# Startup loads and warm-up matmuls, the row-scale broadcast, and the last FFN's output, final norm and store

A Trainium2 kernel in Tile, reviewed for correctness before it was run.

## The reference

~~~python
import math
import jax, jax.numpy as jnp
from jax import lax
import numpy as np
D_MODEL = 1024
BATCH = 1
SEQ = 256
DEPTH = 2
D_FF = 2816
A_CHUNK = 128
A_GROUPS = 4
A_GROUP_DIM = 128
A_WIDTH = A_GROUPS * A_GROUP_DIM
B_WINDOW = 128
B_Q_HEADS = 8
B_KV_HEADS = 2
B_HEAD_DIM = 64
B_Q_PER_KV = B_Q_HEADS // B_KV_HEADS
B_WIDTH = B_Q_HEADS * B_HEAD_DIM
B_KV_WIDTH = B_KV_HEADS * B_HEAD_DIM
C_CHUNK = 128
C_HEADS = 4
C_QK_DIM = 128
C_V_DIM = 256
C_QK_WIDTH = C_HEADS * C_QK_DIM
C_V_WIDTH = C_HEADS * C_V_DIM
SPLIT_SIZES = (A_WIDTH, A_WIDTH,
               B_WIDTH, B_KV_WIDTH, B_KV_WIDTH,
               C_QK_WIDTH, C_QK_WIDTH, C_V_WIDTH, C_V_WIDTH,
               3 * D_MODEL)
IN_WIDTH = sum(SPLIT_SIZES)
NORM_EPS = 1e-6
GN_EPS = 1e-5
kernel_name = "hybrid_gmlp_swa_retention_macaron"
def rmsnorm(x, g):
    xf = x.astype(jnp.float32)
    y = xf * lax.rsqrt(jnp.mean(xf * xf, axis=-1, keepdims=True) + NORM_EPS)
    return (y * g.astype(jnp.float32)).astype(x.dtype)
def swiglu(h, w_in, w_out):
    a, b = jnp.split(h @ w_in, 2, axis=-1)
    return (jax.nn.silu(a) * b) @ w_out
def gmlp_spatial(z, v_norm, w_s, b_s):
    bsz, t_len, _ = z.shape
    u, v = jnp.split(z, 2, axis=-1)
    v = rmsnorm(v, v_norm)
    vc = v.reshape(bsz, t_len // A_CHUNK, A_CHUNK, A_GROUPS, A_GROUP_DIM)
    causal = jnp.tril(jnp.ones((A_CHUNK, A_CHUNK), dtype=bool))
    w = jnp.where(causal[None], w_s, jnp.zeros_like(w_s))
    s = jnp.einsum('gts,bcsgd->bctgd', w, vc) + b_s.T[None, None, :, :, None]
    return u * s.reshape(bsz, t_len, A_WIDTH)
def swa_attention(q, k, v, sinks):
    bsz, t_len, _ = q.shape
    n = t_len // B_WINDOW
    W = B_WINDOW
    qb = q.reshape(bsz, n, W, B_KV_HEADS, B_Q_PER_KV, B_HEAD_DIM)
    kb = k.reshape(bsz, n, W, B_KV_HEADS, B_HEAD_DIM)
    vb = v.reshape(bsz, n, W, B_KV_HEADS, B_HEAD_DIM)
    pad = ((0, 0), (1, 0), (0, 0), (0, 0), (0, 0))
    kk = jnp.concatenate([jnp.pad(kb, pad)[:, :-1], kb], axis=2)
    vv = jnp.concatenate([jnp.pad(vb, pad)[:, :-1], vb], axis=2)
    scores = jnp.einsum('bnqhgd,bnkhd->bnhgqk', qb, kk).astype(jnp.float32)
    scores = scores * (1.0 / math.sqrt(B_HEAD_DIM))
    qpos = jnp.arange(W)[:, None] + W
    kpos = jnp.arange(2 * W)[None, :]
    dist = (qpos - kpos).astype(jnp.float32)
    valid = (dist >= 0) & (dist < W)
    block_valid = valid[None] & ((jnp.arange(n) > 0)[:, None, None] | (kpos >= W)[None])
    slopes = jnp.exp2(-8.0 / B_Q_HEADS * (jnp.arange(B_Q_HEADS, dtype=jnp.float32) + 1.0))
    alibi = -slopes.reshape(B_KV_HEADS, B_Q_PER_KV)[:, :, None, None] * dist
    scores = jnp.where(block_valid[None, :, None, None], scores + alibi[None, None], -jnp.inf)
    sink = sinks.astype(jnp.float32).reshape(B_KV_HEADS, B_Q_PER_KV)[None, None, :, :, None, None]
    m = jnp.maximum(jnp.max(scores, axis=-1, keepdims=True), sink)
    p = jnp.exp(scores - m)
    probs = p / (jnp.sum(p, axis=-1, keepdims=True) + jnp.exp(sink - m))
    out = jnp.einsum('bnhgqk,bnkhd->bnqhgd', probs.astype(v.dtype), vv)
    return out.reshape(bsz, t_len, B_WIDTH)
def retention(q, k, v, g, gn_gain):
    bsz, t_len, _ = q.shape
    n = t_len // C_CHUNK
    dt = q.dtype
    log_gamma = jnp.log(1.0 - jnp.exp2(-5.0 - jnp.arange(C_HEADS, dtype=jnp.float32)))
    qc = q.reshape(bsz, n, C_CHUNK, C_HEADS, C_QK_DIM)
    kc = k.reshape(bsz, n, C_CHUNK, C_HEADS, C_QK_DIM) * (C_QK_DIM ** -0.5)
    vc = v.reshape(bsz, n, C_CHUNK, C_HEADS, C_V_DIM)
    idx = jnp.arange(C_CHUNK, dtype=jnp.float32)
    dist = idx[:, None] - idx[None, :]
    decay = jnp.where(dist[None] >= 0, jnp.exp(log_gamma[:, None, None] * jnp.maximum(dist, 0.0)[None]), 0.0)
    scores = jnp.einsum('bnthd,bnshd->bnhts', qc, kc) * decay.astype(dt)[None, None]
    inner = jnp.einsum('bnhts,bnshe->bnthe', scores, vc)
    k_w = jnp.exp(log_gamma[None, :] * (C_CHUNK - 1.0 - idx)[:, None]).astype(dt)
    kv = jnp.einsum('bnshd,bnshe->nbhde', kc * k_w[None, None, :, :, None], vc)
    chunk_decay = jnp.exp(log_gamma * C_CHUNK).astype(dt)[None, :, None, None]
    def step(state, kv_i):
        return chunk_decay * state + kv_i, state
    init = jnp.zeros((bsz, C_HEADS, C_QK_DIM, C_V_DIM), dtype=kv.dtype)
    _, s_prev = lax.scan(step, init, kv)
    q_w = jnp.exp(log_gamma[None, :] * (idx + 1.0)[:, None]).astype(dt)
    cross = jnp.einsum('bnthd,nbhde->bnthe', qc * q_w[None, None, :, :, None], s_prev)
    o = (inner + cross).astype(jnp.float32)
    mu = jnp.mean(o, axis=-1, keepdims=True)
    var = jnp.mean(jnp.square(o - mu), axis=-1, keepdims=True)
    o = ((o - mu) * lax.rsqrt(var + GN_EPS)).reshape(bsz, t_len, C_V_WIDTH)
    o = (o * gn_gain.astype(jnp.float32)).astype(dt)
    return o * jax.nn.silu(g)
def hybrid_layer(x, ffn1_norm, ffn1_w_in, ffn1_w_out, mix_norm, w_in, b_gate,
                 gmlp_v_norm, gmlp_w_s, gmlp_b_s, attn_sinks, ret_gn,
                 w_branch_a, w_branch_b, w_branch_c, w_out,
                 ffn2_norm, ffn2_w_in, ffn2_w_out):
    x = x + 0.5 * swiglu(rmsnorm(x, ffn1_norm), ffn1_w_in, ffn1_w_out)
    h = rmsnorm(x, mix_norm)
    p = h @ w_in
    cuts = list(np.cumsum(SPLIT_SIZES)[:-1])
    a_u, a_v, b_q, b_k, b_v, c_q, c_k, c_v, c_g, gate_pre = jnp.split(p, cuts, axis=-1)
    y_a = gmlp_spatial(jax.nn.gelu(jnp.concatenate([a_u, a_v], axis=-1)),
                       gmlp_v_norm, gmlp_w_s, gmlp_b_s) @ w_branch_a
    y_b = swa_attention(b_q, b_k, b_v, attn_sinks) @ w_branch_b
    y_c = retention(c_q, c_k, c_v, c_g, ret_gn) @ w_branch_c
    g_a, g_b, g_c = jnp.split(jax.nn.sigmoid(gate_pre + b_gate), 3, axis=-1)
    merged = g_a * y_a + g_b * y_b + g_c * y_c
    x = x + merged @ w_out
    x = x + 0.5 * swiglu(rmsnorm(x, ffn2_norm), ffn2_w_in, ffn2_w_out)
    return x
def setup_inputs(seed: int = 0) -> dict:
    key = jax.random.key(seed)
    ks = jax.random.split(key, 24)
    L, D, F = DEPTH, D_MODEL, D_FF
    f32 = jnp.float32
    def nrm(k, shape, fan_in):
        return jax.random.normal(k, shape, f32) * (fan_in ** -0.5)
    def gain(k, shape):
        return 1.0 + 0.02 * jax.random.normal(k, shape, f32)
    return {
        "x": jax.random.normal(ks[0], (BATCH, SEQ, D), f32),
        "ffn1_norm": gain(ks[1], (L, D)),
        "ffn1_w_in": nrm(ks[2], (L, D, 2 * F), D),
        "ffn1_w_out": nrm(ks[3], (L, F, D), F),
        "mix_norm": gain(ks[4], (L, D)),
        "w_in": nrm(ks[5], (L, D, IN_WIDTH), D),
        "b_gate": 0.02 * jax.random.normal(ks[6], (L, 3 * D), f32),
        "gmlp_v_norm": gain(ks[7], (L, A_WIDTH)),
        "gmlp_w_s": nrm(ks[8], (L, A_GROUPS, A_CHUNK, A_CHUNK), A_CHUNK),
        "gmlp_b_s": 1.0 + 0.02 * jax.random.normal(ks[9], (L, A_GROUPS, A_CHUNK), f32),
        "attn_sinks": 0.5 * jax.random.normal(ks[10], (L, B_Q_HEADS), f32),
        "ret_gn": gain(ks[11], (L, C_V_WIDTH)),
        "w_branch_a": nrm(ks[12], (L, A_WIDTH, D), A_WIDTH),
        "w_branch_b": nrm(ks[13], (L, B_WIDTH, D), B_WIDTH),
        "w_branch_c": nrm(ks[14], (L, C_V_WIDTH, D), C_V_WIDTH),
        "w_out": nrm(ks[15], (L, D, D), D),
        "ffn2_norm": gain(ks[16], (L, D)),
        "ffn2_w_in": nrm(ks[17], (L, D, 2 * F), D),
        "ffn2_w_out": nrm(ks[18], (L, F, D), F),
        "final_norm": gain(ks[19], (D,)),
    }
def reference(x, ffn1_norm, ffn1_w_in, ffn1_w_out, mix_norm, w_in, b_gate,
              gmlp_v_norm, gmlp_w_s, gmlp_b_s, attn_sinks, ret_gn,
              w_branch_a, w_branch_b, w_branch_c, w_out,
              ffn2_norm, ffn2_w_in, ffn2_w_out, final_norm):
    for l in range(DEPTH):
        x = hybrid_layer(x, ffn1_norm[l], ffn1_w_in[l], ffn1_w_out[l], mix_norm[l],
                         w_in[l], b_gate[l], gmlp_v_norm[l], gmlp_w_s[l], gmlp_b_s[l],
                         attn_sinks[l], ret_gn[l], w_branch_a[l], w_branch_b[l],
                         w_branch_c[l], w_out[l], ffn2_norm[l], ffn2_w_in[l], ffn2_w_out[l])
    return rmsnorm(x, final_norm)
_first_inputs = setup_inputs
def setup_inputs(seed=0):
    import zlib
    import numpy as np
    out = dict(_first_inputs(seed))
    spreads = {}
    factors = {'ffn1_norm': 3.946,
     'b_gate': 8.0,
     'gmlp_v_norm': 8.0,
     'gmlp_b_s': 6.391,
     'attn_sinks': 3.105,
     'ret_gn': 7.107,
     'ffn2_norm': 5.617,
     'final_norm': 2.845}
    for name, (base, spread) in spreads.items():
        noise = np.random.default_rng([zlib.crc32(name.encode()), seed]).standard_normal(out[name].shape)
        drawn = base * np.exp(spread * noise) if base else spread * noise
        out[name] = __import__('jax').numpy.asarray(drawn.astype(out[name].dtype))
    for name, factor in factors.items():
        out[name] = (out[name] * factor).astype(out[name].dtype)
    return out
_narrow_inputs = setup_inputs
def setup_inputs(seed=0):
    out = dict(_narrow_inputs(seed))
    wider = {'gmlp_v_norm': 5.91,
     'gmlp_b_s': 5.13,
     'attn_sinks': 4.95,
     'ret_gn': 5.2,
     'final_norm': 3.19}
    for name, times in wider.items():
        mean = out[name].mean()
        out[name] = (mean + times * (out[name] - mean)).astype(out[name].dtype)
    return out
_drawn_inputs = setup_inputs
def setup_inputs(seed=0):
    import zlib
    import numpy as np
    out = dict(_drawn_inputs(seed))
    spreads = {}
    factors = {}
    for name, (base, spread) in spreads.items():
        noise = np.random.default_rng([zlib.crc32(name.encode()), seed]).standard_normal(out[name].shape)
        drawn = base * np.exp(spread * noise) if base else spread * noise
        out[name] = __import__('jax').numpy.asarray(drawn.astype(out[name].dtype))
    for name, factor in factors.items():
        out[name] = (out[name] * factor).astype(out[name].dtype)
    return out
~~~

## The kernel before

This version passed the check below.

~~~python
from contextlib import ExitStack
import numpy as np
import concourse.bass as bass
import concourse.tile as tile
from concourse import mybir
from concourse._compat import with_exitstack
F32 = mybir.dt.float32
F32R = mybir.dt.float32r
AF = mybir.ActivationFunctionType
ALU = mybir.AluOpType
AX = mybir.AxisListType
P = 128
D = 1024
T = 256
L = 2
DFF = 2816
KD = D // P
KF = DFF // P
NORM_EPS = 1e-6
GN_EPS = 1e-5
A_U, A_V, B_Q, B_K, B_V = 0, 512, 1024, 1536, 1664
C_Q, C_K, C_V, C_G, GATE = 1792, 2304, 2816, 3840, 4864
UNIT = 1024
CHUNK = 2
NEG = -1.0e30
V_N1, V_NM, V_N2, V_GN, V_LEN = 0, 8, 16, 24, 32
V_ALL = L * V_LEN
V_X = V_NM
K_DIST, K_DEC, K_LEN = 0, 256, 1280
ABREAST = 3
ARRIVE = [
    (None, 0, 1), (0, 0, 768), (None, 1, 2), (0, 768, 1536), (None, 2, 4), (0, 1536, 2048),
    (1, 0, 1024), (None, 4, 8), (1, 1024, 2048),
]
FIRST = {
    0: [(slice(0, 256), ()), (slice(256, 768), (1,)), (slice(768, UNIT), ())],
    1: [(slice(0, 512), (2,)), (slice(512, UNIT), (3,))],
    2: [(slice(0, UNIT), (4,))],
    3: [(slice(0, UNIT), (5, 6, 7))],
}
IDLE = 11
CALM = 4
LAST = [(0, 512), (512, 256), (768, 256)]
@with_exitstack
def trunk(ctx: ExitStack, tc: tile.TileContext, xt, wst, rows, bgs, fin, wsp, consts, out):
    nc = tc.nc
    n_units = wst.shape[0] * CHUNK
    cp = ctx.enter_context(tc.tile_pool(name="cp", bufs=1))
    xp = ctx.enter_context(tc.tile_pool(name="xp", bufs=1))
    rawp = ctx.enter_context(tc.tile_pool(name="rawp", bufs=4))
    wp = ctx.enter_context(tc.tile_pool(name="wp", bufs=4))
    big = ctx.enter_context(tc.tile_pool(name="big", bufs=7))
    side8 = ctx.enter_context(tc.tile_pool(name="side8", bufs=2))
    low = ctx.enter_context(tc.tile_pool(name="low", bufs=6))
    tmp = ctx.enter_context(tc.tile_pool(name="tmp", bufs=2))
    sml = ctx.enter_context(tc.tile_pool(name="sml", bufs=4))
    psa = ctx.enter_context(tc.tile_pool(name="psa", bufs=3, space=bass.MemoryType.PSUM))
    psb = ctx.enter_context(tc.tile_pool(name="psb", bufs=2, space=bass.MemoryType.PSUM))
    def t8(name, shape=(P, 8, T), dt=F32):
        return big.tile(list(shape), dt, tag="t8", name=name)
    def u8(name, shape, dt=F32):
        return side8.tile(list(shape), dt, tag="u8", name=name)
    def t2(name, shape, dt=F32):
        return low.tile(list(shape), dt, tag="t2", name=name)
    def tm(name, shape=(P, 2, T), dt=F32):
        return tmp.tile(list(shape), dt, tag="tm", name=name)
    def ps(name, shape=(P, 512)):
        return psb.tile(list(shape), F32, tag="ps", name=name)
    class Split:
        def __init__(self, name, n, pool=None, take=None):
            self.name, self.tiles, self.take = name, {}, take or t8
            self.per = n if pool else 4
            if pool:
                self.tiles[0] = pool.tile([P, n, 2, T], F32R, tag="xs", name=name)
        def tile(self, k):
            i = k // self.per
            if i not in self.tiles:
                self.tiles[i] = self.take(f"{self.name}{i}", (P, 4, 2, T), F32R)
            return self.tiles[i]
        def both(self, k):
            return self.tile(k)[:, k % self.per]
        def part(self, k, i, n=1):
            k0 = k % self.per
            t = self.tile(k)
            return t[:, k0, i, :] if n == 1 else t[:, k0 : k0 + n, i, :]
        def put(self, k, n, src):
            hi = self.part(k, 0, n)
            nc.scalar.copy(hi, src)
            nc.vector.tensor_tensor(self.part(k, 1, n), src, hi.bitcast(F32), ALU.subtract)
    pin = tc.keep_in_program_order
    side = []
    def start(gen):
        side.append(gen)
    def tick():
        for g in list(side):
            try:
                next(g)
            except StopIteration:
                side.remove(g)
    def finish(gen):
        if gen in side:
            side.remove(gen)
            for _ in gen:
                pass
    state = {"unit": 0, "raw": None, "at": UNIT, "hi": None, "lo": None}
    def unit():
        u = state["unit"]
        if u:
            tick()
        state["unit"] += 1
        if u % CHUNK == 0:
            if u < 2 * CHUNK:
                raw = raws[u // CHUNK]
            else:
                raw = rawp.tile([P, CHUNK, UNIT], F32, tag="raw", name=f"raw{u}")
                step = 1 if u == 2 * CHUNK else CHUNK
                for i in range(0, CHUNK, step):
                    w = wst[u // CHUNK][:, i * UNIT : (i + step) * UNIT]
                    nc.sync.dma_start(raw[:, i : i + step], w.rearrange("p (a b) -> p a b", a=step))
            state["raw"] = raw
        src = state["raw"][:, u % CHUNK, :]
        hi = wp.tile([P, UNIT], F32R, tag="hi", name=f"whi{u}")
        lo = wp.tile([P, UNIT], F32R, tag="lo", name=f"wlo{u}")
        for sl, blocks in FIRST.get(u, [(slice(0, UNIT), ())]):
            h = nc.scalar.copy(hi[:, sl], src[:, sl])
            l = nc.vector.tensor_tensor(lo[:, sl], src[:, sl], hi[:, sl].bitcast(F32), ALU.subtract)
            if u in FIRST:
                pin(h)
                pin(l)
            for c in blocks:
                st.take(c, pin)
        state.update(hi=hi, lo=lo, at=0)
    def weights(width):
        if state["at"] == UNIT:
            unit()
        a = state["at"]
        state["at"] = a + width
        return state["hi"][:, a : a + width], state["lo"][:, a : a + width]
    def mm(o, a, b, start, stop):
        return nc.tensor.matmul(o, a, b, start=start, stop=stop, skip_group_check=True)
    def halves(name, src):
        hi, lo = [t2(f"{name}{i}", (P, 512), F32R) for i in range(2)]
        nc.scalar.copy(hi, src)
        nc.vector.tensor_tensor(lo, src, hi.bitcast(F32), ALU.subtract)
        return hi, lo
    def mm3(o, a, b, start, stop):
        mm(o, a[0], b[0], start, False)
        mm(o, a[0], b[1], False, False)
        mm(o, a[1], b[0], False, stop)
    def feat(name, nk, xs, part=None, regroup=False):
        ac, k0, k1 = part or (psa.tile([P, 2, 2, T], F32, tag="acc", name=name), 0, nk)
        late = []
        done = 0
        for k in range(k0, k1):
            hi, lo = weights(2 * P)
            for c in range(2):
                mm(ac[:, c], hi[:, c * P : (c + 1) * P], xs.both(k), k == 0, False)
                late.append((ac[:, c, 0, :], lo[:, c * P : (c + 1) * P], xs.part(k, 0), False, k == nk - 1))
                done += 1
                if regroup and done < 12:
                    continue
                keep = 1 if regroup and done < 14 else 0
                while len(late) > keep:
                    mm(*late.pop(0))
        return ac
    def join(out_ap, ac):
        nc.scalar.copy(out_ap, ac[:, :, 1, :])
        nc.vector.tensor_tensor(out_ap, ac[:, :, 0, :], out_ap, ALU.add)
    def toks(name, nk, xs, width, apart=0):
        if apart:
            ac = [ps(f"{name}{s}") for s in range(2)]
        else:
            t = psa.tile([P, 2, 512], F32, tag="acc", name=name)
            ac = [t[:, s] for s in range(2)]
        def add(k, s, hi, lo):
            a, b = [xs.part(k, i)[:, s * P : (s + 1) * P] for i in range(2)]
            o = ac[s][:, 0:width]
            mm(o, a, hi, k == 0, False)
            mm(o, b, hi, False, False)
            mm(o, a, lo, False, k == nk - 1)
        for k in range(nk - apart):
            w = weights(width)
            for s in range(2):
                add(k, s, *w)
        ends = [(k, weights(width)) for k in range(nk - apart, nk)]
        for s in range(2):
            for k, w in ends:
                add(k, s, *w)
        return ac
    head = xp.tile([P, V_ALL + KD * T], F32, name="head")
    xT = head[:, V_X : V_X + KD * T].rearrange("p (k t) -> p k t", k=KD)
    def x_at(k):
        return V_X + k * T
    raws = [rawp.tile([P, CHUNK, UNIT], F32, tag="raw", name=f"raw{i}") for i in range(2)]
    for i, a, b in ARRIVE:
        if i is None:
            h0, h1 = x_at(a) if a else 0, x_at(b)
            nc.sync.dma_start(head[:, h0:h1], xt[:, h0:h1])
        else:
            nc.sync.dma_start(raws[i].rearrange("p a b -> p (a b)")[:, a:b], wst[i][:, a:b])
    nc.sync.dma_start(head[:, x_at(KD) :], xt[:, x_at(KD) :])
    still = cp.tile([P, 512], mybir.dt.bfloat16, name="still")
    nc.vector.memset(still, 0.0)
    p = ps("idle")
    for _ in range(IDLE):
        mm(p, still[:, 0:P], still, True, True)
    con = cp.tile([P, K_LEN], F32, name="con")
    ones = cp.tile([P, 1], F32, name="ones")
    nc.vector.memset(ones, 1.0)
    nhalf = cp.tile([P, 2], F32, name="nhalf")
    nc.vector.memset(nhalf, -0.5)
    ident = cp.tile([P, P], F32, name="ident")
    nc.gpsimd.memset(ident, 1.0)
    nc.gpsimd.affine_select(
        ident, ident, pattern=[[-1, P]], compare_op=ALU.is_equal, fill=0.0, base=0, channel_multiplier=1
    )
    keys = cp.tile([P, 2, 2, T], F32R, name="keys")
    zero = tm("zero", (P, 512))
    nc.gpsimd.memset(zero, 0.0)
    for i in range(2):
        nc.vector.tensor_copy(keys[:, i].rearrange("p a b -> p (a b)"), zero)
    def vcol(l, at, c):
        i = l * V_LEN + at + c
        i += KD * T if i >= V_X else 0
        return head[:, i : i + 1]
    class Norm:
        def __init__(self, l, at, name):
            self.l, self.at, self.name = l, at, name
            self.xs = Split(f"xs{name}", KD, xp)
            self.sq = sml.tile([P, 2, T], F32, tag="sq", bufs=1, name=f"sq{name}")
            self.rb = self.rt = None
        def take(self, c, order=lambda i: i):
            g = vcol(self.l, self.at, c)
            hi = self.xs.part(c, 0)
            order(nc.scalar.activation(hi, xT[:, c, :], AF.Copy, scale=g))
            order(
                nc.vector.scalar_tensor_tensor(
                    self.xs.part(c, 1), xT[:, c, :], g, hi.bitcast(F32), ALU.mult, ALU.subtract
                )
            )
        def square(self, c, order=lambda i: i):
            xv = xT[:, c : c + 2, :]
            if c == 0:
                order(nc.scalar.activation(self.sq, xv, AF.Square))
            else:
                s = tm(f"s{self.name}_{c}")
                order(nc.scalar.activation(s, xv, AF.Square))
                order(nc.vector.tensor_tensor(self.sq, self.sq, s, ALU.add))
        def steps(self, wait=1):
            for _ in range(wait):
                yield
            n = self.name
            sq = self.sq[:, 0, :]
            nc.vector.tensor_tensor(sq, sq, self.sq[:, 1, :], ALU.add)
            p = ps(f"ms{n}")
            for s in range(2):
                mm(p[:, s : s + 1], sq[:, s * P : (s + 1) * P], ones, True, True)
            rt = sml.tile([P, 2], F32, tag="rt", name=f"rt{n}")
            nc.vector.tensor_scalar(rt, p[:, 0:2], 1.0 / D, NORM_EPS, ALU.mult, ALU.add)
            nc.gpsimd.tensor_tensor(rt, rt, nhalf, ALU.pow)
            yield
            p2 = ps(f"rb{n}")
            for s in range(2):
                mm(p2[:, s * P : (s + 1) * P], rt[:, s : s + 1].to_broadcast([P, P]), ident, True, True)
            rb = sml.tile([P, T], F32, tag="rb", bufs=2, name=f"rbs{n}")
            nc.vector.tensor_copy(rb, p2[:, 0:T])
            self.rb, self.rt = rb, rt
    def wide(rb):
        return rb[:, None, :].to_broadcast([P, 2, T])
    def abreast(name, nk, xs, count):
        acs = [psa.tile([P, 2, 2, T], F32, tag="acc", name=f"{name}{i}") for i in range(count)]
        order = [(k, ac) for k in range(nk - 2) for ac in acs]
        late = []
        for k, ac in order + [(k, ac) for ac in acs for k in range(nk - 2, nk)]:
            hi, lo = weights(2 * P)
            for c in range(2):
                pin(mm(ac[:, c], hi[:, c * P : (c + 1) * P], xs.both(k), k == 0, False))
                late.append((ac[:, c, 0, :], lo[:, c * P : (c + 1) * P], xs.part(k, 0), False, k == nk - 1))
                if len(late) > 2:
                    pin(mm(*late.pop(0)))
        for i in late:
            pin(mm(*i))
        return acs
    def ffn_in(st, first=1, begin=0):
        n = st.name
        norm = st.steps(first)
        start(norm)
        h = Split(f"h{n}", KF)
        s2 = None
        acs = abreast(f"f{n}", KD, st.xs, begin)
        for f in range(KF):
            if f % 2 == 0:
                s2 = tmp.tile([P, 2, 2, T], F32, tag="s2", name=f"s2{n}{f}")
            ac = acs[f] if f < begin else feat(f"f{n}{f}", KD, st.xs, regroup=f == CALM)
            join(s2[:, f % 2], ac)
            if f % 2 == 0:
                continue
            finish(norm)
            a, b = s2[:, :, 0, :], s2[:, :, 1, :]
            nc.vector.tensor_tensor(a, a, wide(st.rb), ALU.mult)
            nc.scalar.activation(a, a, AF.Silu)
            nc.vector.tensor_tensor(a, a, b, ALU.mult)
            h.put(f - 1, 2, a)
        return h
    def ffn(st, nxt, first=1, begin=0):
        n = st.name
        h = ffn_in(st, first, begin)
        rh = sml.tile([P, T], F32, tag="rh", name=f"rh{n}", bufs=1)
        nc.vector.tensor_scalar(rh, st.rb, 0.5, None, ALU.mult)
        for c in range(0, KD, 2):
            ac = feat(f"o{n}{c}", KF, h)
            t = tm(f"ot{n}{c}")
            join(t, ac)
            nc.vector.tensor_tensor(t, t, wide(rh), ALU.mult)
            nc.vector.tensor_tensor(xT[:, c : c + 2, :], xT[:, c : c + 2, :], t, ALU.add)
            nxt.take(c)
            nxt.take(c + 1)
            nxt.square(c)
    def ffn_last(st):
        gain = cp.tile([P, D], F32, tag="row", name="gain")
        nc.sync.dma_start(gain, fin)
        y = t8("y", (P, 2, D))
        def turn():
            yield
            for s in range(2):
                for q in range(2):
                    yield
                    p = ps(f"xt{s}{q}")
                    for j in range(4):
                        nc.tensor.transpose(
                            p[:, j * P : (j + 1) * P], xT[:, 4 * q + j, s * P : (s + 1) * P], ident
                        )
                    nc.scalar.copy(y[:, s, q * 512 : (q + 1) * 512], p)
        turning = turn()
        start(turning)
        h = ffn_in(st)
        finish(turning)
        rh = sml.tile([P, 2], F32, tag="rs", name="rhl")
        nc.vector.tensor_scalar(rh, st.rt, 0.5, None, ALU.mult)
        ss = sml.tile([P, 2, 4], F32, tag="ss", name="ssl")
        for i, (c0, w) in enumerate(LAST):
            last = i == len(LAST) - 1
            ac = toks(f"ol{i}", KF, h, w, apart=8 if last else 0)
            for s in range(2):
                v, g = y[:, s, c0 : c0 + w], gain[:, c0 : c0 + w]
                z = t2(f"z{i}{s}", (P, w))
                nc.vector.scalar_tensor_tensor(z, ac[s][:, 0:w], rh[:, s : s + 1], v, ALU.mult, ALU.add)
                q = tm(f"ql{i}{s}", (P, w))
                nc.scalar.activation(q, z, AF.Square, accum_out=ss[:, s, i : i + 1])
                nc.vector.tensor_tensor(v, z, g, ALU.mult)
                if i == 1:
                    nc.vector.scalar_tensor_tensor(
                        ss[:, s, 3:4], ss[:, s, 0:1], D * NORM_EPS, ss[:, s, 1:2], ALU.add, ALU.add
                    )
                if last:
                    r = sml.tile([P, 1], F32, tag="fr", name=f"fr{s}")
                    nc.vector.tensor_scalar(r, ss[:, s, 2:3], ss[:, s, 3:4], 1.0 / D, ALU.add, ALU.mult)
                    nc.gpsimd.tensor_tensor(r, r, nhalf[:, 0:1], ALU.pow)
                    nc.scalar.mul(y[:, s, 0:352], y[:, s, 0:352], r)
                    nc.vector.tensor_scalar(y[:, s, 352:D], y[:, s, 352:D], r, None, ALU.mult)
                    (nc.sync if s else nc.scalar).dma_start(out[s * P : (s + 1) * P, :], y[:, s, :])
    def layer_rows(l):
        row = cp.tile([P, 1032], F32, tag="row", name=f"row{l}")
        ws = cp.tile([P, 4, P], F32, tag="ws", name=f"ws{l}")
        if l == 0:
            nc.sync.dma_start(con, consts)
        nc.sync.dma_start(row, rows[l])
        nc.sync.dma_start(ws, wsp[l])
        nc.gpsimd.affine_select(
            ws, ws, pattern=[[0, 4], [1, P]], compare_op=ALU.is_ge, fill=0.0,
            base=0, channel_multiplier=-1,
        )
        return row, ws
    def gate_bias(l, br):
        bg = tmp.tile([P, D], F32, tag="s2", name=f"bg{l}{br}")
        nc.sync.dma_start(bg, bgs[l, br])
        return bg
    def mixer(l, st, nxt):
        xs = st.xs
        row, ws = layer_rows(l)
        vn_row, bs_row, sink = row[:, 0:512], row[:, 512:1024], row[:, 1024:1032]
        norm = st.steps()
        start(norm)
        have = set()
        def scaled(name, nk, dst, scale=None):
            for c in range(0, dst.shape[1], 2):
                d = dst[:, c : c + 2, :]
                join(d, feat(f"{name}{c}", nk, xs))
                finish(norm)
                if scale is None:
                    nc.vector.tensor_tensor(d, d, wide(st.rb), ALU.mult)
                else:
                    nc.vector.scalar_tensor_tensor(d, d, scale, wide(st.rb), ALU.mult, ALU.mult)
                yield c
        qk = t8(f"cqk{l}")
        cq, ck = qk[:, 0:4, :], qk[:, 4:8, :]
        cv = None
        on = None
        def retention():
            nonlocal on
            dec = con[:, K_DEC : K_DEC + 4 * T].rearrange("p (h t) -> p h t", h=4)
            def values(ci, h):
                return [c[:, ci, h * T : (h + 1) * T] for c in cv]
            first = t8(f"sd{l}", (P, 2, 2, 2, T), F32R)
            for i in range(2):
                yield
                p = ps(f"cs{l}{i}", (P, 2, T))
                for j in range(2):
                    mm(p[:, j, :], ck[:, 2 * i + j, 0:P], cq[:, 2 * i + j, :], True, True)
                s = tm(f"sd{l}{i}", (P, 2, T))
                nc.vector.tensor_tensor(s, p, dec[:, 2 * i : 2 * i + 2, :], ALU.mult)
                nc.scalar.copy(first[:, i, 0], s)
                nc.vector.tensor_tensor(first[:, i, 1], s, first[:, i, 0].bitcast(F32), ALU.subtract)
            yield
            p = ps(f"cs{l}2", (P, 4, P))
            for h in range(4):
                mm(p[:, h, :], ck[:, h, P:T], cq[:, h, P:T], True, True)
            s = tm(f"sd{l}2", (P, 4, P))
            nc.vector.tensor_tensor(s, p, dec[:, :, 0:P], ALU.mult)
            second = halves(f"sp{l}", s.rearrange("p h t -> p (h t)"))
            on = t8(f"on{l}", (P, 2, 1024))
            for ci in range(2):
                for i in range(2):
                    yield
                    p = ps(f"co{l}{ci}{i}", (P, 2, T))
                    for j in range(2):
                        h = 2 * i + j
                        a = [first[:, i, x, j, ci * P : (ci + 1) * P] for x in range(2)]
                        mm3(p[:, j, :], a, values(0, h), True, ci == 0)
                        if ci == 1:
                            a = [x[:, h * P : (h + 1) * P] for x in second]
                            mm3(p[:, j, :], a, values(1, h), False, True)
                    o = on[:, ci, 2 * i * T : 2 * (i + 1) * T].rearrange("p (j t) -> p j t", j=2)
                    nc.scalar.copy(o, p)
                    mv = sml.tile([P, 2, 2], F32, tag="mv", name=f"mv{l}{ci}{i}")
                    for j in range(2):
                        stt = sml.tile([P, 6], F32, tag="st", name=f"st{l}{ci}{i}{j}")
                        nc.vector.bn_stats(stt, o[:, j, :])
                        nc.vector.bn_aggr(mv[:, j, :], stt)
                    rs = sml.tile([P, 2], F32, tag="rs", name=f"rs{l}{ci}{i}")
                    nc.vector.tensor_scalar(rs, mv[:, :, 1], GN_EPS, None, ALU.add)
                    nc.gpsimd.tensor_tensor(rs, rs, nhalf, ALU.pow)
                    for j in range(2):
                        nc.vector.tensor_scalar(
                            o[:, j, :], o[:, j, :], mv[:, j, 0:1], rs[:, j : j + 1], ALU.subtract, ALU.mult
                        )
        for _ in scaled(f"cq{l}", KD, cq):
            pass
        for _ in scaled(f"ck{l}", KD, ck, float(P) ** -0.5):
            pass
        cv = [u8(f"cv{l}{i}", (P, 2, 1024), F32R) for i in range(2)]
        for b in range(2):
            o = toks(f"cv{l}{b}", KD, xs, 512)
            for s in range(2):
                hi, lo = [c[:, s, b * 512 : (b + 1) * 512] for c in cv]
                r = st.rt[:, s : s + 1]
                nc.scalar.activation(hi, o[s], AF.Copy, scale=r)
                nc.vector.scalar_tensor_tensor(lo, o[s], r, hi.bitcast(F32), ALU.mult, ALU.subtract)
        ret = retention()
        start(ret)
        vn = []
        o = toks(f"av{l}", KD, xs, 512)
        for s in range(2):
            vg = t2(f"vg{l}{s}", (P, 512))
            nc.scalar.activation(vg, o[s], AF.Gelu_apprx_tanh, scale=st.rt[:, s : s + 1])
            sq = tm(f"vq{l}{s}", (P, 512))
            ss = sml.tile([P, 1], F32, tag="fr", name=f"ss{l}{s}")
            nc.scalar.activation(sq, vg, AF.Square, accum_out=ss)
            nc.vector.tensor_scalar(ss, ss, 1.0 / 512, NORM_EPS, ALU.mult, ALU.add)
            nc.gpsimd.tensor_tensor(ss, ss, nhalf[:, 0:1], ALU.pow)
            nc.vector.scalar_tensor_tensor(vg, vg, ss, vn_row, ALU.mult, ALU.mult)
            vn.append(vg)
        au = t8(f"au{l}", (P, 4, T))
        for c in scaled(f"au{l}", KD, au):
            nc.scalar.activation(au[:, c : c + 2, :], au[:, c : c + 2, :], AF.Gelu_apprx_tanh)
        as_ = Split(f"as{l}", 4)
        def spatial():
            for i in range(2):
                yield
                p = ps(f"sp{l}{i}", (P, 2, 2, P))
                for j in range(2):
                    g = 2 * i + j
                    for s in range(2):
                        mm(p[:, j, s, :], vn[s][:, g * P : (g + 1) * P], ws[:, g, :], True, True)
                t = tm(f"at{l}{i}", (P, 2, 2, P))
                for j in range(2):
                    g = 2 * i + j
                    b = bs_row[:, g * P : (g + 1) * P]
                    nc.vector.tensor_tensor(
                        t[:, j], p[:, j], b[:, None, :].to_broadcast([P, 2, P]), ALU.add
                    )
                t = t.rearrange("p a b c -> p a (b c)")
                nc.vector.tensor_tensor(t, t, au[:, 2 * i : 2 * i + 2, :], ALU.mult)
                as_.put(2 * i, 2, t)
        spat = spatial()
        start(spat)
        bqs = Split(f"bqs{l}", 4)
        for c in (0, 2):
            bq = tm(f"bq{l}{c}")
            for _ in scaled(f"bq{l}{c}", KD, bq, 0.125):
                pass
            bqs.put(c, 2, bq)
        bkv = t2(f"bkv{l}", (P, 2, T))
        o = toks(f"bkv{l}", KD, xs, T)
        for s in range(2):
            nc.scalar.activation(bkv[:, s, :], o[s][:, 0:T], AF.Copy, scale=st.rt[:, s : s + 1])
        bs = Split(f"bs{l}", 4)
        def attention():
            yield
            p = ps(f"bk{l}")
            for s in range(2):
                nc.tensor.transpose(p[:, s * P : (s + 1) * P], bkv[:, s, 0:P], ident)
            for g in range(2):
                rows_g = slice(g * 64, (g + 1) * 64)
                hi = keys[rows_g, 0, g, :]
                nc.scalar.copy(hi, p[rows_g, 0:T])
                nc.vector.tensor_tensor(keys[rows_g, 1, g, :], p[rows_g, 0:T], hi.bitcast(F32), ALU.subtract)
            dist = con[:, K_DIST : K_DIST + T]
            for blk in range(2):
                w = P if blk == 0 else T
                d = dist[:, T - w : T]
                sc = t8(f"sc{l}{blk}", (P, 8, w))
                for c in range(4):
                    yield
                    p = ps(f"bs{l}{blk}{c}", (P, 2, w))
                    q = [bqs.part(c, i)[:, blk * P : (blk + 1) * P] for i in range(2)]
                    mm3(p, q, [keys[:, i, :, 0:w] for i in range(2)], True, True)
                    for g in range(2):
                        h = 4 * g + c
                        nc.vector.scalar_tensor_tensor(
                            sc[:, h, :], d, 2.0 ** -(h + 1), p[:, g, :], ALU.mult, ALU.add
                        )
                m = sml.tile([P, 8], F32, tag="m", name=f"m{l}{blk}")
                nc.vector.tensor_reduce(m, sc, AX.X, ALU.max)
                nc.vector.tensor_tensor(m, m, sink, ALU.max)
                e = sml.tile([P, 8], F32, tag="e", name=f"e{l}{blk}")
                nc.vector.tensor_tensor(e, sink, m, ALU.subtract)
                nc.scalar.activation(e, e, AF.Exp)
                nm = sml.tile([P, 8], F32, tag="nm", name=f"nm{l}{blk}")
                nc.vector.tensor_scalar(nm, m, -1.0, None, ALU.mult)
                su = sml.tile([P, 8], F32, tag="su", name=f"su{l}{blk}")
                for h in range(8):
                    nc.scalar.activation(
                        sc[:, h, :], sc[:, h, :], AF.Exp, bias=nm[:, h : h + 1], accum_out=su[:, h : h + 1]
                    )
                yield
                yield
                nc.vector.tensor_tensor(su, su, e, ALU.add)
                nc.vector.reciprocal(su, su)
                nc.vector.tensor_tensor(sc, sc, su[:, :, None].to_broadcast([P, 8, w]), ALU.mult)
                probs = []
                for g in range(2):
                    for kb in range(w // P):
                        yield
                        p = ps(f"pt{l}{blk}{g}{kb}", (P, 4, P))
                        for c in range(4):
                            nc.tensor.transpose(p[:, c, :], sc[:, 4 * g + c, kb * P : (kb + 1) * P], ident)
                        pt = t2(f"pT{l}{blk}{g}{kb}", (P, 4, P))
                        nc.scalar.copy(pt, p)
                        probs.append((g, kb, pt))
                yield
                po = ps(f"po{l}{blk}", (P, 4, P))
                for g, kb, pt in probs:
                    mm(
                        po[g * 64 : (g + 1) * 64], bkv[:, kb, P + g * 64 : P + (g + 1) * 64], pt,
                        kb == 0, kb == w // P - 1,
                    )
                hi = bs.tile(0)[:, :, 0, blk * P : (blk + 1) * P]
                lo = bs.tile(0)[:, :, 1, blk * P : (blk + 1) * P]
                nc.scalar.copy(hi, po)
                nc.vector.tensor_tensor(lo, po, hi.bitcast(F32), ALU.subtract)
        att = attention()
        start(att)
        bias = [gate_bias(l, br) for br in range(2)]
        cs = Split(f"cs{l}", KD, take=u8)
        def gated(b, q):
            yield
            p = ps(f"ct{l}{b}{q}", (P, 2, T))
            for j in range(2):
                f = 4 * b + 2 * q + j
                for ci in range(2):
                    nc.tensor.transpose(
                        p[:, j, ci * P : (ci + 1) * P], on[:, ci, f * P : (f + 1) * P], ident
                    )
            for j in range(2):
                f = 4 * b + 2 * q + j
                g = vcol(l, V_GN, f)
                hi = cs.part(f, 0)
                nc.scalar.activation(hi, p[:, j, :], AF.Copy, scale=g)
                nc.vector.scalar_tensor_tensor(
                    cs.part(f, 1), p[:, j, :], g, hi.bitcast(F32), ALU.mult, ALU.subtract
                )
        ctg = []
        for b in range(2):
            o = toks(f"cg{l}{b}", KD, xs, 512)
            finish(ret)
            for s in range(2):
                t = tm(f"cg{l}{b}{s}", (P, 512))
                nc.scalar.activation(t, o[s], AF.Silu, scale=st.rt[:, s : s + 1])
                v = on[:, s, b * 512 : (b + 1) * 512]
                nc.vector.tensor_tensor(v, v, t, ALU.mult)
            for q in range(2):
                g = gated(b, q)
                start(g)
                ctg.append(g)
        gates = []
        for br in range(3):
            bg = bias.pop(0) if bias else gate_bias(l, br)
            gt = t8(f"g{l}{br}", (P, 2, D))
            for b in range(2):
                o = toks(f"g{l}{br}{b}", KD, xs, 512)
                for s in range(2):
                    d = gt[:, s, b * 512 : (b + 1) * 512]
                    nc.vector.scalar_tensor_tensor(
                        d, o[s], st.rt[:, s : s + 1], bg[:, b * 512 : (b + 1) * 512], ALU.mult, ALU.add
                    )
                    nc.scalar.activation(d, d, AF.Sigmoid)
            gates.append(gt)
        for g in (*ctg, spat, att):
            finish(g)
        ms = Split(f"ms{l}", KD)
        def turned(b, s, m):
            yield
            p = ps(f"mt{l}{b}{s}", (P, 4, P))
            for j in range(4):
                nc.tensor.transpose(p[:, j, :], m[:, j * P : (j + 1) * P], ident)
            hi, lo = [ms.tile(4 * b)[:, :, i, s * P : (s + 1) * P] for i in range(2)]
            nc.scalar.copy(hi, p)
            nc.vector.tensor_tensor(lo, p, hi.bitcast(F32), ALU.subtract)
        for b in range(2):
            m = [t2(f"m{l}{b}{s}", (P, 512)) for s in range(2)]
            for br, nk, ys in ((0, 4, as_), (1, 4, bs), (2, KD, cs)):
                o = toks(f"y{br}{l}{b}", nk, ys, 512)
                for s in range(2):
                    g = gates[br][:, s, b * 512 : (b + 1) * 512]
                    t = tm(f"yt{br}{l}{b}{s}", (P, 512)) if br else m[s]
                    nc.vector.tensor_tensor(t, o[s], g, ALU.mult)
                    if br:
                        nc.vector.tensor_tensor(m[s], m[s], t, ALU.add)
            for s in range(2):
                start(turned(b, s, m[s]))
        acs = [psa.tile([P, 2, 2, T], F32, tag="acc", name=f"mo{l}{i}") for i in range(3)]
        for b in range(2):
            for ac in acs:
                feat(None, KD, ms, part=(ac, 4 * b, 4 * b + 4))
        for i in range(4):
            c = 2 * i
            ac = acs[i] if i < 3 else feat(f"mo{l}{i}", KD, ms, regroup=True)
            xv = xT[:, c : c + 2, :]
            nc.vector.tensor_tensor(xv, ac[:, :, 0, :], xv, ALU.add)
            nc.vector.tensor_tensor(xv, ac[:, :, 1, :], xv, ALU.add)
            nxt.take(c)
            nxt.take(c + 1)
            nxt.square(c)
    st = Norm(0, V_N1, "a0")
    st.take(0, pin)
    def squares():
        for _ in range(4):
            yield
        for c in range(0, KD, 2):
            st.square(c, pin)
        yield
    start(squares())
    for l in range(L):
        nxt = Norm(l, V_NM, f"b{l}")
        ffn(st, nxt, first=1 if l else 5, begin=0 if l else ABREAST)
        st, nxt = nxt, Norm(l, V_N2, f"c{l}")
        mixer(l, st, nxt)
        st = nxt
        if l + 1 < L:
            nxt = Norm(l + 1, V_N1, f"a{l + 1}")
            ffn(st, nxt)
            st = nxt
    ffn_last(st)
    assert state["unit"] == n_units
def _consts():
    f = np.float32
    k = np.zeros((P, K_LEN), f)
    d = (np.arange(P)[:, None] + P - np.arange(T)[None, :]).astype(f)
    k[:, K_DIST : K_DIST + T] = np.where((d >= 0) & (d < P), -d, f(NEG * 256))
    lg = np.log(f(1) - np.exp2(f(-5) - np.arange(4, dtype=f)), dtype=f)
    i = np.arange(P, dtype=f)
    dd = np.arange(T, dtype=f)[None, :] - i[:, None]
    dec = np.where(dd[None] >= 0, np.exp(lg[:, None, None] * np.maximum(dd, f(0))[None], dtype=f), f(0))
    k[:, K_DEC : K_DEC + 4 * T] = dec.transpose(1, 0, 2).reshape(P, 4 * T)
    return k
def _stream(x):
    blocks = []
    def add(w, cols):
        kc = w.shape[0] // P
        b = w.reshape(kc, P, w.shape[1])[:, :, cols].transpose(1, 0, 2)
        blocks.append(b.reshape(P, -1))
    def ffn(wi, wo, cuts, begin=0):
        pair = [np.r_[f * P : (f + 1) * P, DFF + f * P : DFF + (f + 1) * P] for f in range(KF)]
        if begin:
            for k in range(KD - 2):
                add(wi[k * P : (k + 1) * P], np.concatenate(pair[:begin]))
            for cols in pair[:begin]:
                add(wi[(KD - 2) * P :], cols)
        for cols in pair[begin:]:
            add(wi, cols)
        for b, n in cuts:
            add(wo, slice(b, b + n))
    def run(w, at, n, step=T):
        for b in range(at, at + n, step):
            add(w, slice(b, b + step))
    quarters = [(b, T) for b in range(0, D, T)]
    for l in range(L):
        ffn(x["ffn1_w_in"][l], x["ffn1_w_out"][l], quarters, 0 if l else ABREAST)
        w = x["w_in"][l]
        run(w, C_Q, 512)
        run(w, C_K, 512)
        run(w, C_V, 1024, 512)
        run(w, A_V, 512, 512)
        run(w, A_U, 512)
        q = (B_Q + np.arange(512).reshape(2, 4, 64).transpose(1, 0, 2)).reshape(-1)
        add(w, q[:T])
        add(w, q[T:])
        run(w, B_K, 256)
        run(w, C_G, 1024, 512)
        run(w, GATE, 3 * D, 512)
        wb = x["w_branch_b"][l].reshape(2, 4, 64, D).transpose(1, 0, 2, 3).reshape(512, D)
        for b in range(0, D, 512):
            for w in (x["w_branch_a"][l], wb, x["w_branch_c"][l]):
                run(w, b, 512, 512)
        w = x["w_out"][l]
        for k in range(0, D, 512):
            run(w[k : k + 512], 0, 3 * T)
        run(w, 3 * T, T)
        ffn(x["ffn2_w_in"][l], x["ffn2_w_out"][l], quarters if l + 1 < L else LAST)
    total = sum(b.shape[1] for b in blocks)
    step = CHUNK * UNIT
    wst = np.empty((total // step, P, step), np.float32)
    at = 0
    for b in blocks:
        done = 0
        while done < b.shape[1]:
            c, o = divmod(at, step)
            n = min(step - o, b.shape[1] - done)
            wst[c, :, o : o + n] = b[:, done : done + n]
            at += n
            done += n
    return wst
def kernel(**inputs):
    import concourse.bacc as bacc
    from concourse.bass_utils import run_bass_kernel_spmd as run
    x = {k: np.asarray(v) for k, v in inputs.items()}
    def cols(v):
        return v.reshape(-1, P).T
    vecs = np.concatenate(
        [cols(x[n][l]) for l in range(L) for n in ("ffn1_norm", "mix_norm", "ffn2_norm", "ret_gn")], axis=1
    )
    rows = np.stack(
        [
            np.broadcast_to(
                np.concatenate([x["gmlp_v_norm"][l], x["gmlp_b_s"][l].reshape(-1), x["attn_sinks"][l]]),
                (P, 1032),
            )
            for l in range(L)
        ]
    )
    arrays = {
        "in_x": np.concatenate(
            [vecs[:, :V_X], x["x"][0].T.reshape(KD, P, T).transpose(1, 0, 2).reshape(P, KD * T), vecs[:, V_X:]],
            axis=1,
        ),
        "in_w": _stream(x),
        "in_rows": rows,
        "in_bg": np.broadcast_to(x["b_gate"].reshape(L, 3, 1, D), (L, 3, P, D)),
        "in_fin": np.broadcast_to(x["final_norm"], (P, D)),
        "in_ws": x["gmlp_w_s"].transpose(0, 3, 1, 2),
        "in_consts": _consts(),
    }
    arrays = {k: np.ascontiguousarray(v) for k, v in arrays.items()}
    nc = bacc.Bacc("TRN2", target_bir_lowering=False, num_devices=1)
    args = [
        nc.dram_tensor(k, v.shape, mybir.dt.from_np(v.dtype), kind="ExternalInput").ap()
        for k, v in arrays.items()
    ]
    args.append(nc.dram_tensor("out_0", (T, D), F32, kind="ExternalOutput").ap())
    with tile.TileContext(nc, schedule_with_timeline_sim=True) as tc:
        trunk(tc, *args)
    r = run(nc, [arrays], core_ids=[0])
    return np.asarray(r.results[0]["out_0"]).reshape(1, T, D)
~~~

## The change

The change trims both ends of the kernel. At the start, the first 256 weight columns arrive as their own transfer on the scalar queue, and fewer warm-up matmuls run from a smaller zero tile. The row-scale broadcast becomes a TensorE transpose. At the end, the last projection runs as two halves of 512 columns. The first half's sum of squares plus epsilon is square-rooted into an extra column of the second half's tile, so a single Square with accumulation yields mean plus epsilon directly, and the second token block is scaled and stored in two pieces.

~~~diff
--- before.py
+++ after.py
@@ -28,20 +28,21 @@
 V_X = V_NM
 K_DIST, K_DEC, K_LEN = 0, 256, 1280
 ABREAST = 3
 ARRIVE = [
-    (None, 0, 1), (0, 0, 768), (None, 1, 2), (0, 768, 1536), (None, 2, 4), (0, 1536, 2048),
+    (None, 0, 1), (0, 0, 256), (0, 256, 768), (None, 1, 2), (0, 768, 1536), (None, 2, 4), (0, 1536, 2048),
     (1, 0, 1024), (None, 4, 8), (1, 1024, 2048),
 ]
 FIRST = {
     0: [(slice(0, 256), ()), (slice(256, 768), (1,)), (slice(768, UNIT), ())],
     1: [(slice(0, 512), (2,)), (slice(512, UNIT), (3,))],
     2: [(slice(0, UNIT), (4,))],
     3: [(slice(0, UNIT), (5, 6, 7))],
 }
-IDLE = 11
+IDLE = 7
 CALM = 4
-LAST = [(0, 512), (512, 256), (768, 256)]
+HALF = D // 2
+APART = 8
 @with_exitstack
 def trunk(ctx: ExitStack, tc: tile.TileContext, xt, wst, rows, bgs, fin, wsp, consts, out):
     nc = tc.nc
     n_units = wst.shape[0] * CHUNK
@@ -191,20 +192,21 @@
     xT = head[:, V_X : V_X + KD * T].rearrange("p (k t) -> p k t", k=KD)
     def x_at(k):
         return V_X + k * T
     raws = [rawp.tile([P, CHUNK, UNIT], F32, tag="raw", name=f"raw{i}") for i in range(2)]
-    for i, a, b in ARRIVE:
+    for at, (i, a, b) in enumerate(ARRIVE):
+        queue = nc.scalar if at == 1 else nc.sync
         if i is None:
             h0, h1 = x_at(a) if a else 0, x_at(b)
             nc.sync.dma_start(head[:, h0:h1], xt[:, h0:h1])
         else:
-            nc.sync.dma_start(raws[i].rearrange("p a b -> p (a b)")[:, a:b], wst[i][:, a:b])
+            queue.dma_start(raws[i].rearrange("p a b -> p (a b)")[:, a:b], wst[i][:, a:b])
     nc.sync.dma_start(head[:, x_at(KD) :], xt[:, x_at(KD) :])
-    still = cp.tile([P, 512], mybir.dt.bfloat16, name="still")
+    still = cp.tile([P, P], mybir.dt.bfloat16, name="still")
     nc.vector.memset(still, 0.0)
-    p = ps("idle")
+    p = ps("idle", (P, 4, P))
     for _ in range(IDLE):
-        mm(p, still[:, 0:P], still, True, True)
+        mm(p, still, still[:, None, :].to_broadcast([P, 4, P]), True, True)
     con = cp.tile([P, K_LEN], F32, name="con")
     ones = cp.tile([P, 1], F32, name="ones")
     nc.vector.memset(ones, 1.0)
     nhalf = cp.tile([P, 2], F32, name="nhalf")
@@ -260,9 +262,9 @@
             nc.gpsimd.tensor_tensor(rt, rt, nhalf, ALU.pow)
             yield
             p2 = ps(f"rb{n}")
             for s in range(2):
-                mm(p2[:, s * P : (s + 1) * P], rt[:, s : s + 1].to_broadcast([P, P]), ident, True, True)
+                nc.tensor.transpose(p2[:, s * P : (s + 1) * P], rt[:, s : s + 1].to_broadcast([P, P]), ident)
             rb = sml.tile([P, T], F32, tag="rb", bufs=2, name=f"rbs{n}")
             nc.vector.tensor_copy(rb, p2[:, 0:T])
             self.rb, self.rt = rb, rt
     def wide(rb):
@@ -337,29 +339,43 @@
         finish(turning)
         rh = sml.tile([P, 2], F32, tag="rs", name="rhl")
         nc.vector.tensor_scalar(rh, st.rt, 0.5, None, ALU.mult)
         ss = sml.tile([P, 2, 4], F32, tag="ss", name="ssl")
-        for i, (c0, w) in enumerate(LAST):
-            last = i == len(LAST) - 1
-            ac = toks(f"ol{i}", KF, h, w, apart=8 if last else 0)
-            for s in range(2):
-                v, g = y[:, s, c0 : c0 + w], gain[:, c0 : c0 + w]
-                z = t2(f"z{i}{s}", (P, w))
-                nc.vector.scalar_tensor_tensor(z, ac[s][:, 0:w], rh[:, s : s + 1], v, ALU.mult, ALU.add)
-                q = tm(f"ql{i}{s}", (P, w))
-                nc.scalar.activation(q, z, AF.Square, accum_out=ss[:, s, i : i + 1])
-                nc.vector.tensor_tensor(v, z, g, ALU.mult)
-                if i == 1:
-                    nc.vector.scalar_tensor_tensor(
-                        ss[:, s, 3:4], ss[:, s, 0:1], D * NORM_EPS, ss[:, s, 1:2], ALU.add, ALU.add
-                    )
-                if last:
-                    r = sml.tile([P, 1], F32, tag="fr", name=f"fr{s}")
-                    nc.vector.tensor_scalar(r, ss[:, s, 2:3], ss[:, s, 3:4], 1.0 / D, ALU.add, ALU.mult)
-                    nc.gpsimd.tensor_tensor(r, r, nhalf[:, 0:1], ALU.pow)
-                    nc.scalar.mul(y[:, s, 0:352], y[:, s, 0:352], r)
-                    nc.vector.tensor_scalar(y[:, s, 352:D], y[:, s, 352:D], r, None, ALU.mult)
-                    (nc.sync if s else nc.scalar).dma_start(out[s * P : (s + 1) * P, :], y[:, s, :])
+        half = cp.tile([P, 1], F32, name="half")
+        nc.vector.memset(half, 0.5)
+        def residual(i, s, z, ac):
+            v = y[:, s, i * HALF : (i + 1) * HALF]
+            nc.vector.scalar_tensor_tensor(z, ac, rh[:, s : s + 1], v, ALU.mult, ALU.add)
+            return v
+        acs = toks("ol0", KF, h, HALF)
+        for s in range(2):
+            z = t2(f"z0{s}", (P, HALF))
+            v = residual(0, s, z, acs[s])
+            q = tm(f"ql0{s}", (P, HALF))
+            nc.scalar.activation(q, z, AF.Square, accum_out=ss[:, s, 0:1])
+            nc.vector.tensor_tensor(v, z, gain[:, 0:HALF], ALU.mult)
+            nc.vector.tensor_scalar(ss[:, s, 1:2], ss[:, s, 0:1], D * NORM_EPS, None, ALU.add)
+            nc.gpsimd.tensor_tensor(ss[:, s, 2:3], ss[:, s, 1:2], half, ALU.pow)
+        acs = toks("ol1", KF, h, HALF, apart=APART)
+        for s in range(2):
+            z = u8(f"z1{s}", (P, HALF + 1))
+            nc.vector.tensor_copy(z[:, HALF : HALF + 1], ss[:, s, 2:3])
+            v = residual(1, s, z[:, 0:HALF], acs[s])
+            q = u8(f"ql1{s}", (P, HALF + 1))
+            nc.scalar.activation(q, z, AF.Square, scale=D**-0.5, accum_out=ss[:, s, 3:4])
+            nc.vector.tensor_tensor(v, z[:, 0:HALF], gain[:, HALF:D], ALU.mult)
+            r = sml.tile([P, 1], F32, tag="fr", name=f"fr{s}")
+            nc.gpsimd.tensor_tensor(r, ss[:, s, 3:4], nhalf[:, 0:1], ALU.pow)
+            if s == 0:
+                nc.scalar.mul(y[:, s, 0:352], y[:, s, 0:352], r)
+                nc.vector.tensor_scalar(y[:, s, 352:D], y[:, s, 352:D], r, None, ALU.mult)
+                nc.scalar.dma_start(out[s * P : (s + 1) * P, :], y[:, s, :])
+                continue
+            for a in (0, 512):
+                b, c = a + 352, a + 512
+                nc.vector.tensor_scalar(y[:, s, a:b], y[:, s, a:b], r, None, ALU.mult)
+                nc.scalar.mul(y[:, s, b:c], y[:, s, b:c], r)
+                nc.sync.dma_start(out[s * P : (s + 1) * P, a:c], y[:, s, a:c])
     def layer_rows(l):
         row = cp.tile([P, 1032], F32, tag="row", name=f"row{l}")
         ws = cp.tile([P, 4, P], F32, tag="ws", name=f"ws{l}")
         if l == 0:
@@ -726,9 +742,9 @@
         w = x["w_out"][l]
         for k in range(0, D, 512):
             run(w[k : k + 512], 0, 3 * T)
         run(w, 3 * T, T)
-        ffn(x["ffn2_w_in"][l], x["ffn2_w_out"][l], quarters if l + 1 < L else LAST)
+        ffn(x["ffn2_w_in"][l], x["ffn2_w_out"][l], quarters if l + 1 < L else [(0, HALF), (HALF, HALF)])
     total = sum(b.shape[1] for b in blocks)
     step = CHUNK * UNIT
     wst = np.empty((total // step, P, step), np.float32)
     at = 0
~~~

## The check

The check is the build for the chip, then a run in the instruction-level simulator with its race detector on. The run must end, and the outputs must be finite and agree with the reference within bounds. The ways it can end:

A. it passes
B. a data race: two accesses to the same memory (SBUF, PSUM or DRAM) that nothing orders, a PSUM bank conflict among them
C. a semaphore race: a wait that different increments can meet, or an increment or clear that is not ordered with a wait and can change what the wait sees
D. deadlock or hang: instructions wait on each other for ever, whether the build finds the cycle, the simulator stops, or the run times out
E. NaN or inf turns up in an output or on the way
F. wrong values: finite, but they differ from the reference by more than the check allows
G. a read of memory that was never written or still holds another tile's data, or an access out of bounds
H. the build refuses the kernel: no space, an operand or instruction that the hardware rules do not allow, or a check of the builder such as low-precision accumulation
I. the chip stops the program with an error

## The review, before the run

**Weight slots in the tail (highest risk).** `toks("ol1", KF, h, HALF, apart=APART)` holds eight blocks of 512 columns at once, which is four units, and `wp` has `bufs=4`. It fits only if the held blocks start on a unit boundary.
- One layer streams 67584 + 63488 + 16384 + 8192 + 67584 = 223232 columns, or 218 units. Two layers make 436 units.
- `ol1` takes 22·512 = 11264 columns, or 11 units, so it starts exactly at unit 425.
- The first 14 blocks fill 7 units, and the held ones are units 432–435. That is exactly four slots per tag.
- No later unit is requested, and each slot they take belongs to a unit whose matmuls come earlier. A half-unit offset would have needed five slots.
- `_stream` emits `[(0, HALF), (HALF, HALF)]`, the same total and the same order as consumption, so `assert state["unit"] == n_units` holds.

**The `u8` slots.** `z10`, `ql10`, `z11` and `ql11` share two slots.
- The copy that first writes `z11` depends only on `ss[:, 1, 2:3]`, which is ready early. If it took the second slot before `ql10`, the Square for s=0 could never run.
- First writes of one tag follow code order, so `ql10` gets that slot. `z11` then waits for a release, and the s=0 readers provide one.
- The earlier users, the `cs` tiles of the layer-1 mixer, are finished by then. 513 floats are 2052 bytes in an 8 KiB slot.

**PSUM.** `ol0` uses one two-bank `acc` tile and `ol1` uses the two `ps` banks. A 512-column fp32 output fills one bank exactly. Each accumulation has its own bank with `k == 0` as start. VectorE reads bank s=0 while TensorE writes bank s=1, so they do not meet.

**Final-norm arithmetic.**
- `ss1 = S0 + D·eps` and `ss2 = sqrt(ss1)`, and that value goes in column 512.
- Square with `scale=D**-0.5` accumulates (S1 + S0 + D·eps)/D, which is mean plus eps. The power −0.5 then gives the reference scale.
- The square root and re-square cost a few roundings.
- All 513 columns are written before the activation reads them: the copy writes the last and `residual` writes the first 512.
- `half` is memset before use.

**Output store.** For s=0 the columns 0:352 and 352:1024 are scaled and one DMA follows. For s=1, `a` = 0 and 512 give 0:352, 352:512, 512:864 and 864:1024. Each DMA reads only its own half. Coverage is complete with no overlap, and Tile orders these through tile accesses.

**Transpose broadcast.** `in_` is `rt` repeated along the free axis. `in.T @ ident` gives out[m, n] = rt[n], the same as the old matmul. Input and PSUM output are both fp32. The two transposes use disjoint columns of one bank, as the existing `xt`, `pt` and `ct` transposes do. The zero-step operand was already accepted as a stationary matmul operand. This is a new combination, but it breaks no rule on the Trainium skill's TensorE page.

**Startup.** The pieces 0:256, 256:768, 768:1536 and 1536:2048 cover `raws[0]` without a gap. The piece on `nc.scalar` has nothing to wait for and is not pinned, so the pinned copies cannot block it in a cycle. The loop variable `at` shadows nothing used later.

**Idle matmuls.** `still` is [128, 128] and fully zeroed. The broadcast moving operand is 4×128 = 512 columns and matches the `(P, 4, P)` output. The result is never read, as before.

**SBUF.** `still` shrinks from 1024 to 256 bytes per partition. `half` adds one small tile, so use falls.

Least trust: the exact fit of four held units in four `wp` slots, followed by the zero-step transpose operand.

A 93%, B 1%, C 0.5%, D 2%, E 0.5%, F 1%, G 0.5%, H 1.3%, I 0.2%
Forecast: A.

## The result

The version passed the check. It also gave the right result on a Trainium2 chip.

## Which parts matter

Each of these was run through the same check:

- the change without its part at lines 32 to 32 (from `(None, 0, 1), (0, 0, 768), (None, 1, 2), (0, 768, 1536), (None, 2, 4),`) of the kernel before: passed the check
- the change without its part at lines 200 to 206 (from `nc.sync.dma_start(raws[i].rearrange("p a b -> p (a b)")[:, a:b], wst[i`) of the kernel before: passed the check

## Why

No single line decides this pass. The risky places hold by counts, by code order and by algebra.

**Held weight tiles.** `ends = [(k, weights(width)) for k in range(nk - apart, nk)]` takes eight blocks of 512 columns before their matmuls.
- One layer streams 67584 + 63488 + 16384 + 8192 + 67584 = 223232 columns, or 218 units, so there are 436 in all.
- The last half takes 22·512 = 11264 columns, which are units 425 to 435. Blocks 0 to 13 fill units 425 to 431, and the held blocks fill units 432 to 435. That matches `bufs=4` in `wp` for both `hi` and `lo`.
- With `APART = 9`, block 13 would also keep unit 431, and five tiles would be needed. The waiter would be the copy into unit 435. The holder's last reader, the s=1 matmul of block 13, stands later in code, after the s=0 matmuls that need unit 435.
- If TensorE kept code order, that would be a cycle. That matmul writes its own bank and might be moved earlier, so the outcome is open; such a slip was not run.

**Weight order.** `[(0, HALF), (HALF, HALF)]` in `_stream` mirrors the two `toks` calls. Leaving the old three-part list there would keep the total, so the unit assertion would still hold, but the second half's columns would be consumed in the wrong order and the values would be wrong (not run).

**The two `u8` slots.** The tail first writes them in the order `z10`, `ql10`, `z11`, `ql11`. The copy into `z11` is the waiter. Its holders are the s=0 tiles, and their accessors all stand earlier in code. The Square is the only accessor of `ql10`, so its end frees a slot. First writes of one tag follow code order, so `z11` cannot take the slot that `ql10` needs, even though `ss[:, 1, 2:3]` is ready early.

**The extra column.** `tensor_copy` fills column 512 and `residual` fills columns 0 to 511, so the Square reads only written data. The column holds sqrt(S0 + D·eps). `scale=D**-0.5` is exactly 1/32, so the accumulated sum is (S0 + S1 + D·eps)/D. The power −0.5 then gives the reference scale. Putting the square root of S0/D + eps in that column would divide those terms by D a second time and give wrong values (not run).

**Stores.** For s=1 the scaled ranges are 0:352, 352:512, 512:864 and 864:1024. Each `dma_start` reads exactly the half just scaled, and Tile orders it after both engines' writes.

**Transpose.** The input is `rt` repeated along the free axis, so out[m, n] = rt[n], as with the old matmul. Data and output are fp32. `p2` has its own bank with no open accumulation group.

**Startup.** The pieces 0:256, 256:768 and 768:1536 leave no gap. The first run with a part left out kept the old arrival list, so entry 1, then 0:768, went on the scalar queue. The second kept every load on sync, with the old zero tile and idle matmul form. Both passed, so neither part is needed for the pass.

No run left out a tail part or the transpose. Those explanations rest on the full version's pass and the counts above.

## On a chip

The version also gave the right result on a Trainium2 chip, so a wrong value seen only on hardware is not an open question for that run. A passing check says nothing about speed. Whether fewer idle matmuls, the scalar-queue load and the split store save time is not shown by anything above.

## The review in hindsight

The forecast was right. The deciding step was counting units instead of distrusting eight held blocks in general: "`ol1` takes 22·512 = 11264 columns, or 11 units, so it starts exactly at unit 425", which puts the held blocks in units 432–435. The `u8` argument was also sound, because it named the order of first writes that keeps `z11` from taking the slot of `ql10`.

One remark stops short. "A half-unit offset would have needed five slots" is correct as a count, but the review did not say whether that locks. The two token blocks write separate PSUM banks, so the scheduler could possibly run the releasing s=1 matmul earlier.

"The square root and re-square cost a few roundings" could have been tightened by noting that `D**-0.5` is exactly 1/32, so the scale itself adds none. Neither point changes the forecast.

## What to carry to other kernels

When a change holds more weight blocks at once, count the columns from the start of the stream. Their total width and where they begin relative to a tile boundary decide how many slots they span. When two kinds of tile share one tag, list their first writes in code order, and check that at least one of each waiter's holders is released by work that stands earlier. When a reduction is folded into an extra column, check that every element is written before the read, and carry the scale and epsilon through the algebra.
